# A change to a kernel

A Trainium2 kernel in raw Bass. Each change is traced through the code before it is run; then its result is given, and at the end why.

## The inputs

From the reference program:

~~~python
D_MODEL = 1024
BATCH = 1
SEQ = 2048
DEPTH = 2
DEC_BATCH = 8
DEC_SEQ = 1
PAST_LEN = 4096
PAGE_SIZE = 128
HEAD_DIM = 64
GROUP_W = D_MODEL // 4
CONV_W = GROUP_W
CONV_K = 3
RWKV_W = GROUP_W
RWKV_HEADS = RWKV_W // HEAD_DIM
LORA_W = 64
LORA_A = 64
RWKV_SHIFT_W = 3 * RWKV_W + LORA_W + LORA_A
MLA_HEADS = GROUP_W // HEAD_DIM
Q_RANK = 256
KV_RANK = 128
NOPE_DIM = 64
ROPE_DIM = 32
V_DIM = HEAD_DIM
MLA_W = MLA_HEADS * V_DIM
N_MEM = 256
MEM_HEADS = 4
MEM_W = MEM_HEADS * HEAD_DIM
D_MIX = CONV_W + RWKV_W + MLA_W + MEM_W
IN_SPLITS = (CONV_W, CONV_W, CONV_W, CONV_W, RWKV_SHIFT_W, RWKV_W, Q_RANK, KV_RANK, ROPE_DIM, MLA_W, MEM_W, MEM_W)
D_IN = 4 * CONV_W + RWKV_SHIFT_W + RWKV_W + Q_RANK + KV_RANK + ROPE_DIM + MLA_W + 2 * MEM_W
RWKV_SPLITS = (RWKV_W, RWKV_W, RWKV_W, LORA_W, LORA_A)
Q_BLOCK = 128
RMS_EPS = 1e-6
LNX_EPS = 64e-5
ROPE_BASE = 10000.0
DECAY_SCALE = 0.6065306597
MLA_SCALE = (NOPE_DIM + ROPE_DIM) ** -0.5
NEG_INF = -1e30
~~~

The reference program's inputs, by name, type and shape:

~~~text
x_prompt: float32 [1, 2048, 1024]
x_sample: float32 [8, 1, 1024]
cache_ckv: float32 [2, 320, 128, 128]
cache_krope: float32 [2, 320, 128, 32]
cache_mem_k: float32 [2, 8, 256, 4, 64]
cache_mem_v: float32 [2, 8, 256, 4, 64]
state_conv: float32 [2, 8, 2, 256]
state_rwkv_shift: float32 [2, 8, 896]
state_rwkv: float32 [2, 8, 4, 64, 64]
page_table: int32 [8, 32]
mem_prompt: float32 [1, 256, 1024]
pre_norm_g: float32 [2, 1024]
post_norm_g: float32 [2, 1024]
w_in: float32 [2, 1024, 3360]
w_out: float32 [2, 1024, 1024]
conv_w: float32 [2, 3, 256]
rwkv_mu: float32 [2, 896]
rwkv_w0: float32 [2, 256]
rwkv_w2: float32 [2, 64, 256]
rwkv_a0: float32 [2, 256]
rwkv_a2: float32 [2, 64, 256]
rwkv_k_k: float32 [2, 256]
rwkv_k_a: float32 [2, 256]
rwkv_r_k: float32 [2, 4, 64]
rwkv_lnx_g: float32 [2, 256]
rwkv_lnx_b: float32 [2, 256]
mla_q_norm_g: float32 [2, 256]
mla_w_uq: float32 [2, 256, 384]
mla_kv_norm_g: float32 [2, 128]
mla_w_uk: float32 [2, 128, 4, 64]
mla_w_uv: float32 [2, 128, 4, 64]
mem_norm_g: float32 [2, 1024]
w_mem_k: float32 [2, 1024, 256]
w_mem_v: float32 [2, 1024, 256]
~~~

## The kernel

This version passes the check below. Parts that the changes do not touch are left out, as marked.

~~~python
from contextlib import ExitStack
import concourse.bass as bass
import numpy as np
from concourse import mybir
F32 = mybir.dt.float32
BF16 = mybir.dt.bfloat16
I32 = mybir.dt.int32
ALU = mybir.AluOpType
ACT = mybir.ActivationFunctionType
AX = mybir.AxisListType.X
MULT, ADD, SUB, POW, MAX, MIN = ALU.mult, ALU.add, ALU.subtract, ALU.pow, ALU.max, ALU.min
P = 128
# ... lines 13 to 17 left out
T = 256
# ... lines 19 to 22 left out
NH = 4
PAST, PAGE, NPHYS = 4096, 128, 320
NPG = PAST // PAGE
R, RD, NOPE = 128, 32, 64
# ... lines 27 to 52 left out
CONSTS = [("ident", 128), ("bones", 128), ("ones", 128), ("mgram", 192), ("m1t", 64), ("mlev", 6 * 64),
# ... lines 54 to 62 left out
def constants():
# ... lines 64 to 73 left out
    lev = [(lr // (2 * w) == lq // (2 * w)) & (lr % (2 * w) >= w) & (lq % (2 * w) < w) for w in (1, 2, 4, 8, 16, 32)]
    put("m1t", ((lq // 2 == lr // 2) & (lq % 2 == 1) & (lr % 2 == 0)) * 1.0)
    put("mlev", np.concatenate(lev, 1) * 1.0)
    put("id64", (r % 64 == np.arange(64)[None, :]) * 1.0)
    put("scan", np.broadcast_to((np.arange(T) % C != 0)[None, :] * 1.0, (P, T)))
# ... lines 79 to 83 left out
def rope_tables():
    half = RD // 2
    inv = np.power(np.float32(10000.0), (-np.arange(half, dtype=np.float32) / np.float32(half)))
# ... lines 87 to 107 left out
    def at(self, it, k):
        return it * self.n + (k + self.base)
def build_program(nc, a):
    ctx = ExitStack()
    with ctx:
# ... lines 113 to 157 left out
        XX = sb("XX", [P, NH, 2, P])
# ... lines 159 to 174 left out
        PP = [ctx.enter_context(nc.psum_tensor(f"bank{i}", [P, 512], F32)) for i in range(8)]
# ... lines 176 to 181 left out
        An = [flat3(OO)[:, i * 256:(i + 1) * 256].rearrange("p (h t) -> p h t", h=NH) for i in (0, 1)]
        Om = [flat3(OO)[:, i * 256:(i + 1) * 256].rearrange("p (h t) -> p h t", h=NH) for i in (2, 3)]
# ... lines 184 to 189 left out
        Qs = [flat4(PT)[:, i * 256:(i + 1) * 256].rearrange("p (h t) -> p h t", h=NH) for i in range(2)]
        XI = [flat4(XX)[:, i * 512:(i + 1) * 512].rearrange("p (k h t) -> p k h t", k=2, h=NH) for i in range(2)]
# ... lines 192 to 240 left out
        mlev = K("mlev").rearrange("p (a q) -> p a q", a=6)
        def bc(ap, shape):
            return ap.broadcast_to(shape)
# ... lines 244 to 308 left out
        s_qrd = sig("inverse_first_read", 10)
        s_xx = sig("inverse_second_product", 10)
        s_xxr = sig("inverse_updated", 10)
# ... lines 312 to 402 left out
        def _(sp):
# ... lines 404 to 408 left out
            for l in range(L):
# ... lines 410 to 444 left out
                put(postg[:, :], a["post_norm_g"][sl, :].broadcast_to([P, D]))
# ... lines 446 to 557 left out
        def _(pe):
            def mm(out, lhsT, rhs, start=True, stop=True):
                return pe.matmul(out, lhsT, rhs, start=start, stop=stop, skip_group_check=True)
# ... lines 561 to 613 left out
            def rest(B, n):
                for s in range(B.steps, B.steps + n):
                    if s < 16:
                        tile(B, 17 + s // 8, s % 8, s % 8 + 1)
                    elif s < 24:
                        h, t = (s - 16) // 2, s % 2
                        if s % 4 == 0:
                            pe.wait_ge(s_qn.h, s_qn.at(B.it, 1))
                            pe.wait_ge(s_pa.h, s_pa.at(B.ip, 18 + h // 2))
                        q = mm(PP[6 + h // 2][:, (h % 2) * T:(h % 2 + 1) * T], wuq[:, t, h, :], qd[:, t, :], t == 0, t == 1)
                        if s % 4 == 3:
                            q.then_inc(s_qp.h, 1)
                    elif s < 28:
                        h = s - 24
                        if h == 0:
                            pe.wait_ge(s_qpr.h, s_qpr.at(B.it, 1))
                        q = mm(PP[6][64 * (h % 2):64 * (h % 2) + 64, (h // 2) * T:(h // 2 + 1) * T], wukn[:, h * NOPE:(h + 1) * NOPE], ckr[:, :])
                        if h == 3:
                            q.then_inc(s_ql.h, 1)
                    elif s < 32:
                        j = (s - 28) // 2
                        if s == 28:
                            pe.wait_ge(s_qpr.h, s_qpr.at(B.it, 2))
                            pe.wait_ge(s_krr.h, s_krr.at(B.it, 1))
                        if s % 2 == 0:
                            tr(PP[7][:, j * P:(j + 1) * P], ckr[:, j * P:(j + 1) * P], P)
                        else:
                            q = tr(PP[7][:, T + j * RD:T + (j + 1) * RD], krr[:, j * P:(j + 1) * P], RD)
                        if s == 31:
                            q.then_inc(s_kr.h, 1)
                    elif s < 34:
                        if s == 32:
                            pe.wait_ge(s_qla.h, s_qla.at(B.it, 1))
                        q = mm(PP[6][:, (s - 32) * T:(s - 31) * T], ckr[:, (s - 32) * P:(s - 31) * P], wuv[:, :])
                        if s == 33:
                            q.then_inc(s_kr.h, 1)
                    else:
                        tile(B, 19 + (s - 34) // 8, (s - 34) % 8, (s - 34) % 8 + 1)
                B.steps += n
# ... lines 653 to 670 left out
                mm(halves(6, B.n), bones, T2[:, :, 0:B.n]).then_inc(s_sqd.h, 1)
            def latent_norms(B):
                pe.wait_ge(s_sq.h, s_sq.at(B.it, 2))
                mm(PP[7][:, 0:B.n], ones, sqn[:, 0, 0:B.n])
                mm(PP[7][:, T:T + B.n], ones, sqn[:, 1, 0:B.n], True, False)
                mm(PP[7][:, T:T + B.n], ones, sqn[:, 2, 0:B.n], False, True).then_inc(s_sqd.h, 1)
            def bonus(B):
                pe.wait_ge(s_sq.h, s_sq.at(B.it, 3))
                mm(halves(3 if B.prompt else 6, B.n), bones, T2[:, :, 0:B.n]).then_inc(s_sqd.h, 1)
            def queries(B):
                n = B.n
                pe.wait_ge(s_qn.h, s_qn.at(B.it, 1))
                pe.wait_ge(s_lor.h, s_lor.at(B.it, 1))
                for h in range(NH):
                    for t in range(2):
                        last = mm(PP[4 + h // 2][:, (h % 2) * T:(h % 2) * T + n], wuq[:, t, h, :],
                                  qd[:, t, 0:n], t == 0, t == 1)
                last.then_inc(s_qp.h, 2)
            def latent_queries(B):
                n = B.n
                pe.wait_ge(s_bor.h, s_bor.at(B.it, 1))
                pe.wait_ge(s_qpr.h, s_qpr.at(B.it, 2))
                pe.wait_ge(s_qlr.h, s_qlr.at(B.l, 1))
                for h in range(NH):
                    last = mm(PP[4 + h // 2][:, (h % 2) * T:(h % 2) * T + n], wukT[:, h, :], Q96[0:NOPE, h, 0:n])
                last.then_inc(s_ql.h, 1)
            def latents(B):
                w = min(B.n, P)
                pe.wait_ge(s_qla.h, s_qla.at(B.it, 1))
                pe.wait_ge(s_krr.h, s_krr.at(B.it, 1))
                for j in range(B.tiles):
                    tr(PP[5][0:w, j * P:j * P + P], ckr[:, j * P:j * P + w], P)
                    last = tr(PP[6][0:w, j * RD:(j + 1) * RD], krr[:, j * P:j * P + w], RD)
                last.then_inc(s_kr.h, 2)
            def rwkv_chunks(B):
                ip = B.ip
                pe.wait_ge(s_pa.h, s_pa.at(ip, 15))
                bonus(B)
                pe.wait_ge(s_rt.h, s_rt.at(B.it, 1))
                def natural(j):
                    if j:
                        pe.wait_ge(s_ntr.h, s_ntr.at(ip, 2))
                        pe.wait_ge(s_anr.h, s_anr.at(ip, 1))
                    for p in range(2):
                        for i, src in enumerate((pr[:, 4 + p, 1 + j * P:1 + (j + 1) * P], Kt[:, p, j * P:(j + 1) * P],
                                                 Bp[:, p, j * P:(j + 1) * P])):
                            tr(PP[4 + p][:, i * P:(i + 1) * P], src, P)
                    for p in range(2):
                        for c in range(2):
                            for h in range(2):
                                o = 3 * P + p * 64
                                last = mm(PP[4 + h][half(c), o:o + 64], KR[half(h), p, j, 0, half(c)], Bp[half(h), p, tok(j, c)])
# ... lines 723 to 728 stand in the diff
                    for p in range(2):
                        for col, src in ((0, Bp), (P, Kt)):
                            for c in range(2):
                                for h in range(2):
                                    last = mm(PP[2 * j + h][half(c), p * T + col:p * T + col + P], src[half(h), p, tok(j, c)],
                                              KR[half(h), p, j, :, half(c)])
                    last.then_inc(s_gr.h, 1)
                def first_product(lev, j):
                    pe.wait_ge(s_om.h, s_om.at(ip, lev * 2 + j + 1))
                    if lev == 0:
                        pe.wait_ge(s_gm.h, s_gm.at(ip, j + 1))
# ... lines 740 to 748 stand in the diff
                    for j in range(2):
                        for p in range(2):
                            for h in range(2):
                                for c in range(2):
                                    o = T + j * P + p * 64
                                    mm(PP[1 + 2 * h][half(c), o:o + 64], gram[j][half(c), 2 * p + h, 1, :],
                                       nats[j][half(c), p, 0, half(h)], j == 0 and p == 0, False)
                def second_product(lev, j):
# ... lines 757 to 770 stand in the diff
                rest(B, 4)
                pe.wait_ge(s_bor.h, s_bor.at(B.it, 1))
                grams(1)
                rest(B, 4)
                natural(1)
                rest(B, 12)
                for lev in range(5):
                    first_product(lev, 0)
                    first_product(lev, 1)
                    if lev == 0:
                        values_of_chunks()
                    rest(B, 3)
                    second_product(lev, 0)
                    second_product(lev, 1)
                    rest(B, 3)
                for j in range(2):
                    for c in range(2):
                        n = j * 2 + c
                        if n == 0:
                            pe.wait_ge(s_xxr.h, s_xxr.at(ip, 9))
                        else:
                            pe.wait_ge(s_sur.h, s_sur.at(ip, n))
                        for p in range(2):
                            for h in range(2):
                                o = T + j * P + p * 64
                                last = mm(PP[1 + 2 * h][half(c), o:o + 64], KR[half(h), p, j, 0, half(c)], BD[half(h), p, :], False, True)
                        last.then_inc(s_x0.h, 1)
                        if n == 1:
                            pe.wait_ge(s_xxr.h, s_xxr.at(ip, 10))
                        if j:
                            pe.wait_ge(s_yr.h, s_yr.at(ip, c + 1))
                        for p in range(2):
                            for h in range(2):
                                mm(PP[4 + c][half(h), p * 64:(p + 1) * 64], BD[half(h), p, :], KR[half(h), p, j, 1, half(c)], p == 0, False)
                        for p in range(2):
                            for h in range(2):
                                mm(PP[2][half(h), p * 64:(p + 1) * 64], nats[j][half(c), p, 1, half(h)], nats[j][half(c), p, 0, half(h)], p == 0, False)
                        rest(B, 2)
                        pe.wait_ge(s_x0r.h, s_x0r.at(ip, n + 1))
                        for p in range(2):
                            for h in range(2):
                                last = mm(PP[0][half(c), p * P + 64 * h:p * P + 64 * h + 64], XI[j][half(c), 0, 2 * p + h, :], X0[half(c), p, half(h)])
                        last.then_inc(s_sa.h, 1)
                        rest(B, 2)
                        pe.wait_ge(s_sar.h, s_sar.at(ip, n + 1))
                        for p in range(2):
                            for h in range(2):
                                last = mm(PP[2][half(h), p * 64:(p + 1) * 64], nats[j][half(c), p, 2, half(h)], SA[half(c), p, half(h)], False, True)
                        last.then_inc(s_su.h, 1)
                        for p in range(2):
                            for h in range(2):
                                o = PP[4 + c][half(h), p * 64:(p + 1) * 64]
                                mm(o, nats[j][half(c), p, 0, half(h)], gram[j][half(c), 2 * p + h, 2, :], False, False)
                                last = mm(o, SA[half(c), p, half(h)], gram[j][half(c), 2 * p + h, 0, :], False, True)
                        last.then_inc(s_y.h, 1)
                        rest(B, 2)
                rest(B, 82 - B.steps)
            def attention(B, l, m, e):
                n0, n = steps_before(l, m, e), 8 * (m + 1)
                def scores(c):
                    _, kc, p, j, h = chunk_of(c, m)
                    w = chunk_width(B, c, m)
                    mm(PP[score_bank(c)][:, 0:w], Q96[:, 2 * p + h, j * P:(j + 1) * P],
                       keysT[:, 2 * p + h, kc * KC:kc * KC + w]).then_inc(s_as.h, 1)
                def turn(c):
                    pe.wait_ge(s_ae.h, n0 + c + 1)
                    if c >= 2:
                        pe.wait_ge(s_ar[chunk_of(c - 2, m)[4]].h, n0 // 2 + copies_of(c - 2, m) + 1)
                    for i in range(chunk_width(B, c, m) // P):
                        last = tr(PP[2 + c % 2][:, i * P:(i + 1) * P], Sm[:, c % 2, i * P:(i + 1) * P], P)
                    last.then_inc(s_at.h, 1)
                def values(x):
                    c = (2 * (x // (m + 1)) + 1) * (m + 1) + x % (m + 1)
                    _, kc, p, j, _ = chunk_of(c, m)
                    pe.wait_ge(s_ar[0].h, n0 // 2 + x + 1)
                    pe.wait_ge(s_ar[1].h, n0 // 2 + x + 1)
                    even, odd = PTe[(2 * p + j) % 2][x % (m + 1)], PTo[x % 4]
                    k = chunk_width(B, c, m) // P
                    o = slice((2 * p + j) * P, (2 * p + j + 1) * P)
                    for i in range(k):
                        first, final = x % (m + 1) == 0 and i == 0, x % (m + 1) == m and i == k - 1
                        v = vals[:, kc * 4 + i, 2 * p * HD:(2 * p + 2) * HD]
                        mm(PP[4][0:HD, o], v[:, 0:HD], even[:, i // 2, i % 2, :], first, final)
                        last = mm(PP[4][HD:P, o], v[:, HD:P], odd[:, i, :], first, final)
                    last.then_inc(s_av.h, 1)
                pe.wait_ge(s_kvd.h, s_kvd.at(B.it, 1))
                pe.wait_ge(s_krt.h, s_krt.at(B.ip, 2))
                pe.wait_ge(s_pa.h, s_pa.at(B.ip, NTILES - 2))
                pe.wait_ge(s_yr.h, s_yr.at(B.ip, 4))
# ... lines 860 to 886 left out
            def memory_scores(B, j):
                J = slice(j * P, (j + 1) * P)
                for h in range(2):
                    q = slice(64 * h, 64 * h + 64)
# ... lines 891 to 975 left out
            def decode(n, slot):
# ... lines 977 to 989 left out
                def rotary(half):
                    if half == 0:
# ... lines 992 to 995 left out
                    for i in range(4):
                        last = tr(PP[6][:, i * P:(i + 1) * P], krg[:, (4 * half + i) * P:(4 * half + i + 1) * P], P)
                    last.then_inc(s_dt.h, 1)
                def scores(half):
                    pe.wait_ge(s_dtr.h, s_dtr.at(n, 10 if half else 5))
                    out = [PP[7][32 * j:32 * j + 32, half * P:(half + 1) * P] for j in range(4)]
# ... lines 1002 to 1004 left out
                    for j in range(4):
                        last = mm(out[j], QRz[:, b, :], krT[half][:, j * P:(j + 1) * P], False, True)
# ... lines 1007 to 1041 left out
                elif slot == 7:
                    pe.wait_ge(s_dsr.h, s_dsr.at(n, 1))
                    for half in range(2):
                        last = tr(PP[6][:, half * P:(half + 1) * P], dS[:, half * P:(half + 1) * P], P)
# ... lines 1046 to 1112 left out
        def _(v):
            def drain():
                v.drain()
            def scalars(ap, n):
                return ap.unsqueeze(2).broadcast_to([ap.shape[0], ap.shape[1], n])
# ... lines 1118 to 1140 left out
            def shift(B, a0, a1, seen):
# ... lines 1142 to 1145 left out
                if B.prompt:
                    v.tensor_copy(halo[:, a0:a1], pr[:, a0:a1, n:n + 1].rearrange("p a o -> p (a o)"))
                    v.tensor_tensor(d, pr[:, a0:a1, 0:n], cur, SUB)
                else:
                    v.tensor_copy(raw[:, a0:a1, :], cur)
                    v.tensor_tensor(d, shs[:, a0:a1, 0:n], cur, SUB)
# ... lines 1152 to 1159 left out
            def rwkv_prepare(B):
# ... lines 1161 to 1181 left out
                if B.prompt:
# ... lines 1183 to 1185 left out
                    last = v.tensor_tensor(T3[:, :, :], Ls[:, :, :], sw[:, :, :], SUB)
# ... lines 1187 to 1268 left out
            def rotary(B, part):
                cos, sin = (cs[NOPE:NOPE + RD, i:i + 1, :].broadcast_to([RD, NH, T]) for i in range(2))
# ... lines 1271 to 1277 left out
                v.tensor_scalar(keysT[NOPE:NOPE + RD, :, bass.ds(B.tok, T)], krr[:, :].unsqueeze(1).broadcast_to([RD, NH, T]), 1.0, None, MULT)\
# ... lines 1279 to 1283 left out
                v.tensor_copy(u[:, :, 0:2], u[:, :, T:T + 2])
                seen_tiles(B, 19)
                v.tensor_tensor(mix[:, 0:2, :], mix[:, 0:2, :], T3[:, :, :], MULT)
                v.wait_ge(s_ge.h, s_ge.at(B.ip, 1))
                v.scalar_tensor_tensor(sw[:, :, :], sw[:, :, :], 1.0, aa[:, :, :], ADD, MULT)
                drain()
                v.scalar_tensor_tensor(mix[:, 0:2, :], mix[:, 0:2, :], 0.5, sw[:, :, :], MULT, MULT)
            def gate(B, i, g):
                x = mix[:, 2 + 2 * i:4 + 2 * i, :]
                v.wait_ge(s_ge.h, s_ge.at(B.ip, i + 2))
                v.scalar_tensor_tensor(x, g[:, :, :], 1.0, x, ADD, MULT)
            def rotate_queries(B):
                n = B.n
                cos, sin = (cs[0:RD, i:i + 1, 0:n].broadcast_to([RD, NH, n]) for i in range(2))
                v.wait_ge(s_qp.h, s_qp.at(B.it, 2))
                tmp, qs = OT[0:RD, :, 0:n], qr[0:RD, :, 0:n]
                for i in range(2):
                    H = slice(2 * i, 2 * i + 2)
                    q = [PP[4 + i][a0:a0 + RD, :].rearrange("p (a t) -> p a t", a=2)[:, :, 0:n] for a0 in (NOPE, NOPE + RD)]
                    v.tensor_tensor(qs[:, H, :], q[0], cos[:, H, :], MULT)
                    v.tensor_tensor(tmp[:, H, :], q[1], sin[:, H, :], MULT)
                drain()
                v.tensor_tensor(qr2[:, :, :], qs, tmp, ADD).then_inc(s_qlr.h, 1)
            def rotate_keys(B):
                n = B.n
                v.wait_ge(s_cs.h, s_cs.at(B.it, 32))
                v.tensor_tensor(krp[:, 0:n], krp[:, 0:n], cs[0:RD, 1, 0:n], MULT)
                v.tensor_tensor(krr[:, 0:n], krr[:, 0:n], cs[0:RD, 0, 0:n], MULT)
                drain()
                v.tensor_tensor(krr[:, 0:n], krr[:, 0:n], krp[:, 0:n], ADD).then_inc(s_krr.h, 1)
            def store_latents(B):
                v.wait_ge(s_kr.h, s_kr.at(B.it, 1))
                v.tensor_copy(st[:, 47:48], st[:, 46:47]).then_inc(s_kvd.h, 1)
                drain()
            def rwkv_chunks(B):
                ip = B.ip
                def level_block(lev, j):
                    if lev:
                        v.wait_ge(s_q.h, s_q.at(ip, (lev - 1) * 2 + j + 1))
                    v.tensor_tensor(Om[j], An[j], mlev[:, lev + 1:lev + 2, :].broadcast_to([P, NH, 64]), MULT).then_inc(s_om.h, 1)
                for j in range(2):
                    v.wait_ge(s_gr.h, s_gr.at(ip, j + 1))
                    for h in range(2):
                        g4 = PP[2 * j + h][:, :].rearrange("p (a k t) -> p a k t", a=2, k=4)
                        v.tensor_tensor(XI[j][:, 0, h:h + 3:2, :], g4[:, :, 0, :], K("m1t").unsqueeze(1).broadcast_to([P, 2, 64]), MULT)
                        last = v.tensor_tensor(gram[j][:, h:h + 3:2, :, :], g4[:, :, 1:4, :],
                                               mgram.unsqueeze(1).broadcast_to([P, 2, 3, 64]), MULT)
                    last.then_inc(s_gm.h, 1)
                    if j == 0:
                        bonus(B)
                    v.wait_ge(s_ntr.h, s_ntr.at(ip, 2 * j + 2))
                    for h in range(2):
# ... lines 1336 to 1342 stand in the diff
                    level_block(0, j)
                    if j == 0:
                        convolution_input(B)
                        latents(B)
                for lev in range(5):
                    if lev < 4:
                        for j in range(2):
                            level_block(lev + 1, j)
                    if lev < 2:
                        convolution(B, lev)
                    elif lev < 4:
                        rotary(B, lev - 2)
                    for j in range(2):
                        v.wait_ge(s_xx.h, s_xx.at(ip, lev * 2 + j + 1))
                        k = 2 if lev < 4 else 1
                        d = PP[4 + j][:, :].rearrange("p (h k t) -> p k h t", h=NH, k=2)[:, 0:k, :, :]
                        v.tensor_tensor(XI[j][:, 0:k, :, :], XI[j][:, 0:k, :, :], d, SUB).then_inc(s_xxr.h, 1)
                    drain()
                for j in range(2):
                    for c in range(2):
                        Q = slice(64 * c, 64 * c + 64)
                        n = j * 2 + c
                        t = j * P + c * 64 + 63
                        v.tensor_tensor(Sd[:, :, :], BD[:, :, :], eP[:, :, t:t + 1].broadcast_to([P, 2, HD]), MULT)
                        v.wait_ge(s_x0.h, s_x0.at(ip, n + 1))
                        for h in range(2):
                            o = T + j * P
                            last = v.tensor_copy(X0[Q, :, 64 * h:64 * h + 64], PP[1 + 2 * h][Q, o:o + P].rearrange("p (a t) -> p a t", a=2))
                        last.then_inc(s_x0r.h, 1)
                        if n == 1:
                            convolution(B, 2)
                        elif n == 3:
                            gate(B, 0, Ls)
                        v.wait_ge(s_sa.h, s_sa.at(ip, n + 1))
                        v.tensor_scalar(SA[Q, :, :], PP[0][Q, 0:T].rearrange("p (a t) -> p a t", a=2), -1.0, None, MULT).then_inc(s_sar.h, 1)
                        drain()
                        v.wait_ge(s_su.h, s_su.at(ip, n + 1))
                        for p in range(2):
                            last = v.scalar_tensor_tensor(BD[:, p, :], PP[2][:, p * HD:(p + 1) * HD], eP[:, p, t:t + 1], Sd[:, p, :], MULT, ADD)
                        last.then_inc(s_sur.h, 1)
                        drain()
            def centre(B):
                n = B.n
                y = yy[:, :, 0:n]
                v.wait_ge(s_lm.h, s_lm.at(B.it, 1))
                v.scalar_tensor_tensor(y, halves(2, n), -1.0 / HD, y, MULT, ADD)
                drain()
                if B.prompt:
                    v.wait_ge(s_av.h, pairs_done(B) + s_av.base)
                v.tensor_tensor(T2[:, :, 0:n], y, y, MULT).then_inc(s_lc.h, 1)
            def variance(B):
                n = B.n
                v.wait_ge(s_lv.h, s_lv.at(B.it, 1))
                v.tensor_scalar(T1[:, :, 0:n], halves(2, n), 1.0 / HD, LN_EPS, MULT, ADD).then_inc(s_rw.h, 1)
            def rwkv_finish(B):
                n = B.n
                y, t = yy[:, :, 0:n], T1[:, :, 0:n]
                v.wait_ge(s_rd.h, s_rd.at(B.it, 2))
                v.reciprocal(t, t)
                drain()
                v.tensor_tensor(y, y, t, MULT)
                drain()
                for p in range(2):
                    v.tensor_scalar(yy[:, p, 0:n], yy[:, p, 0:n], V("lg", p), V("lb", p), MULT, ADD)
                drain()
                v.tensor_tensor(y, y, bon[:, :, 0:n], ADD)
                drain()
                v.scalar_tensor_tensor(mx(B)[:, 2:4, 0:n], mx(B)[:, 2:4, 0:n], 0.5, y, MULT, MULT).then_inc(s_lvr.h, 1)
            def attention(B, l, m, e):
                n0, n = steps_before(l, m, e), 8 * (m + 1)
                def masked_max(c):
                    row, kc, _, _, _ = chunk_of(c, m)
# ... lines 1415 to 1466 left out
            def residual(B):
# ... lines 1468 to 1470 left out
                for j in range(B.tiles):
# ... lines 1472 to 1477 left out
                    for i in range(2):
                        q = slice(i * 512, (i + 1) * 512)
# ... lines 1480 to 1487 left out
            def spread(vec3, sig_out, l, i):
# ... lines 1489 to 1491 left out
                for a_ in range(2):
                    last = v.tensor_tensor(e4[:, :, a_, :], vec3[:, a_, :].unsqueeze(2).broadcast_to([P, NS, 64]),
                                           K("id64").unsqueeze(1).broadcast_to([P, NS, 64]), MULT)
                last.then_inc(sig_out.h, 1)
            def sample_rwkv(l):
# ... lines 1497 to 1501 left out
                for i in range(5):
# ... lines 1503 to 1505 left out
                    for q in range(2):
# ... lines 1507 to 1516 left out
                        elif i == 2:
                            v.tensor_tensor(w_, rows, scalars(sab[:, 8 * q:8 * q + 8], 64), MULT)
                            drain()
                            v.tensor_tensor(SD[:, 8 * q:8 * q + 8, :], SD[:, 8 * q:8 * q + 8, :], w_, SUB)
                        elif i == 3:
                            for b in range(4):
                                vb = pr[:, 4:6, 1 + 4 * q + b:2 + 4 * q + b].broadcast_to([P, 2, 64])
# ... lines 1524 to 1536 left out
            def sample_queries(l):
# ... lines 1538 to 1540 left out
                v.tensor_tensor(f(T1f[:, 0:32]), ql[:, :, 0:n], ckr[:, 0:n].unsqueeze(1).broadcast_to([P, NH, n]), MULT)
                v.tensor_tensor(f(T3f[0:RD, 0:32]), qr2[:, :, 0:n], krr[:, 0:n].unsqueeze(1).broadcast_to([RD, NH, n]), MULT)\
# ... lines 1543 to 1549 left out
            def decode_operands(n):
                b = n % NS
                v.tensor_copy(QLd, ql[:, :, b].unsqueeze(1).broadcast_to([P, 4, NH]))
                v.tensor_tensor(X0[:, :, :], smq[:, :, b:b + 1].broadcast_to([P, 2, P]), ident.unsqueeze(1).broadcast_to([P, 2, P]), MULT)\
                    .then_inc(s_qe.h, 1)
            def decode_memory_scores(n):
                v.wait_ge(s_dml.h, s_dml.at(n, 32))
                v.wait_ge(s_qbr.h, s_qbr.at(n, 1))
                v.tensor_tensor(dmt, dmk[:, :, :], flat3(SA).unsqueeze(1).broadcast_to([P, 2, 256]), MULT)
# ... lines 1559 to 1569 left out
            def decode_shift(n):
# ... lines 1571 to 1577 left out
                v.tensor_tensor(sd[:, 32:36], sns[:, b, :], PP[7][:, 400:404], SUB)
                v.tensor_tensor(sd[:, 40:48].rearrange("p (t h) -> p t h", t=2), sd[:, 64:72].rearrange("p (t h) -> p t h", t=2),
                                PP[7][:, 404:408].unsqueeze(1).broadcast_to([P, 2, NH]), SUB).then_inc(s_dm2.h, 1)
            def decode_finish(n):
# ... lines 1582 to 1584 left out
                v.tensor_tensor(fin[:, 4:8], sd[:, 48:52], sck[:, b:b + 1].broadcast_to([P, NH]), MULT)
# ... lines 1586 to 1594 left out
            def sample_memory(l):
                v.reciprocal(msum[:, :, :, :].rearrange("p b a h -> p (b a h)"), msum[:, :, :, :].rearrange("p b a h -> p (b a h)"))
                drain()
                for h in range(2):
                    H = slice(64 * h, 64 * h + 64)
# ... lines 1600 to 1701 left out
        def _(act):
# ... lines 1703 to 1709 left out
            for l in range(L):
# ... lines 1711 to 1739 left out
                def tile_cols(j):
                    return slice(j * P, (j + 1) * P)
                def take_tile(B, t, o):
# ... lines 1743 to 1745 left out
                    if B.ns:
                        act.activation(sproj[0:f, t, :], PP[bank][0:f, T:T + NS], ACT.Copy)
                    if f == 64:
                        act.activation(krp[:, :], PP[bank][RD:2 * RD, 0:T], ACT.Copy)
                    act.activation(o, PP[bank][0:o.shape[0], 0:T], ACT.Copy).then_inc(s_pa.h, 1)
                def begin(B):
# ... lines 1752 to 1754 left out
                    def take(name):
                        for t, (g, i, c, f) in enumerate(TILES):
# ... lines 1757 to 1768 left out
                            else:
                                if f == 64:
                                    act.activation(krp[:, 0:n], sproj[RD:2 * RD, t, :], ACT.Copy)
                                act.activation(o, sproj[0:o.shape[0], t, :], ACT.Copy).then_inc(s_pas.h, 1)
# ... lines 1773 to 1798 left out
                    else:
                        last = act.activation(eN[:, :, 0:n], Ls[:, :, 0:n], ACT.Copy)
# ... lines 1801 to 1809 left out
                    for i in range(2):
                        last = act.activation(Q96[0:NOPE, 2 * i:2 * i + 2, 0:n], halves(4 + i, n, NOPE), ACT.Copy)
                    last.then_inc(s_qpr.h, 2)
                    act.wait_ge(s_ql.h, s_ql.at(it, 1))
                    for i in range(2):
                        last = act.activation(ql[:, 2 * i:2 * i + 2, :], halves(4 + i, n), ACT.Copy)
# ... lines 1816 to 1819 left out
                    act.activation(cko[0:n, :], PP[5][0:n, 0:P], ACT.Copy)
                    act.activation(kro[0:n, 0, :], PP[6][0:n, 0:RD], ACT.Copy).then_inc(s_coe.h, 1)
# ... lines 1822 to 1824 left out
                def decode(n, t):
                    def keys(g, order):
                        act.wait_ge(s_dt.h, s_dt.at(n, order))
                        act.activation(kTs[g % 4], PP[4 + g % 2][:, :], ACT.Copy).then_inc(s_dtr.h, 1)
                    def rotary(half, order):
                        act.wait_ge(s_dt.h, s_dt.at(n, order))
                        act.activation(krT[half], PP[6][:, :], ACT.Copy).then_inc(s_dtr.h, 1)
# ... lines 1832 to 1837 left out
                    elif t == 3:
                        rotary(0, 5)
                        act.wait_ge(s_qb.h, s_qb.at(n, 1))
                        act.activation(flat3(SA), PP[7][:, 0:256], ACT.Copy).then_inc(s_qbr.h, 1)
# ... lines 1842 to 1845 left out
                        rotary(1, 8)
                        keys(6, 9)
                        keys(7, 10)
                    elif t == 6:
                        act.wait_ge(s_ds.h, s_ds.at(n, 2))
                        act.activation(dS, PP[7][:, 0:2 * P], ACT.Copy).then_inc(s_dsr.h, 1)
                    elif t == 9:
                        act.wait_ge(s_dm2.h, s_dm2.at(n, 1))
                        sc = PP[6][:, 0:2 * P].rearrange("p (g x) -> p g x", x=32)
                        pb = Pb.rearrange("p (g c h) -> p g c h", g=8, h=NH)
                        for h in range(NH):
                            act.activation(pb[:, :, :, h], sc[:, :, h:16:NH], ACT.Exp, bias=sd[:, 28 + h:29 + h], scale=MLA_SCALE,
                                           accum_out=sd[:, 52 + h:53 + h])
                        act.activation(sd[:, 48:52], sd[:, 32:36], ACT.Exp, scale=MLA_SCALE)
                        act.activation(sd[:, 56:64], sd[:, 40:48], ACT.Exp, scale=MEM_SCALE).then_inc(s_dxe.h, 1)
                    elif t == 10:
                        act.wait_ge(s_dv.h, s_dv.at(n, 1))
                        for j in range(4):
                            last = act.activation(dav4[32 * j:32 * j + NH, :], PP[7][32 * j:32 * j + NH, 256:384], ACT.Copy)
                        last.then_inc(s_dvc.h, 1)
                def finish(B):
                    it, w = B.ot, min(B.n, P)
                    act.wait_ge(s_wou.h, s_wou.at(it, KD))
                    for j in range(B.tiles):
                        for i in range(2):
                            last = act.activation(junk[0:w, (2 * j + i) * 512:(2 * j + i + 1) * 512], PP[4 + 2 * j + i][0:w, :], ACT.Square,
                                                  accum_out=st[0:w, 8 + 2 * j + i:9 + 2 * j + i])
                    last.then_inc(s_os.h, 1)
                    if not B.prompt:
                        act.wait_ge(s_of.h, s_of.at(it, 1))
                        act.dma_start(xres[sn, S:S + NS, :].rearrange("a p d -> p (a d)"), xin[0:NS, 0, :]).then_inc(s_od.h, 16)
                def variance_root(B):
                    act.wait_ge(s_rw.h, s_rw.at(B.it, 2))
                    act.activation(T1[:, :, 0:B.n], T1[:, :, 0:B.n], ACT.Sqrt).then_inc(s_rd.h, 1)
                def block(B, m, e):
                    ip = B.ip
                    begin(B)
                    take_tile(B, 15, u[:, 0, 2:2 + T])
                    take_tile(B, 16, u[:, 1, 2:2 + T])
                    def natural(j):
                        act.wait_ge(s_nt.h, s_nt.at(ip, j + 1))
                        for p in range(2):
                            act.activation(nats[j][:, p, :, :], PP[4 + p][:, 0:3 * P].rearrange("p (a t) -> p a t", t=P), ACT.Copy).then_inc(s_ntr.h, 1)
                    def queries(i):
                        act.wait_ge(s_qp.h, s_qp.at(B.it, i + 1))
                        H = slice(2 * i, 2 * i + 2)
                        x = PP[6 + i][:, :].rearrange("p (a t) -> p a t", a=2)
                        act.activation(Q96[0:NOPE, H, :], x[0:NOPE], ACT.Copy)
                        act.activation(qr[NOPE:NOPE + RD, H, :], x[NOPE:NOPE + RD], ACT.Copy)
                        act.activation(Q96[NOPE:NOPE + RD, H, :], x[NOPE + RD:P], ACT.Copy).then_inc(s_qpr.h, 1)
                    def level(lev):
                        for j in range(2):
                            act.wait_ge(s_q.h, s_q.at(ip, lev * 2 + j + 1))
                            if lev:
                                act.wait_ge(s_xx.h, s_xx.at(ip, (lev - 1) * 2 + j + 1))
                            act.activation(Qs[j], PP[2 * j][:, 0:T].rearrange("p (a t) -> p a t", t=64), ACT.Copy).then_inc(s_qrd.h, 1)
                    def rwkv_out(n):
                        act.wait_ge(s_y.h, s_y.at(ip, n + 1))
                        if n == 0:
                            act.wait_ge(s_cv.h, s_cv.at(ip, 1))
                        act.activation(yy[:, :, n * 64:(n + 1) * 64], PP[4 + n % 2][:, 0:P].rearrange("p (a t) -> p a t", a=2), ACT.Copy).then_inc(s_yr.h, 1)
                    def gate(x, g):
                        act.drain()
                        act.activation(g[:, :, :], x, ACT.Tanh, scale=0.5).then_inc(s_ge.h, 1)
                    natural(0)
                    take_tile(B, 17, mix[:, 0, :])
                    natural(1)
                    take_tile(B, 18, mix[:, 1, :])
                    if B.block == 1:
                        act.wait_ge(s_sts.h, s_sts.at(l, s_sts.n))
                    queries(0)
                    level(0)
                    queries(1)
                    level(1)
                    act.wait_ge(s_ql.h, s_ql.at(B.it, 1))
                    for h in range(2):
                        last = act.activation(keysT[0:NOPE, h:h + 3:2, bass.ds(B.tok, T)],
                                              PP[6][64 * h:64 * h + 64, :].rearrange("p (a t) -> p a t", a=2), ACT.Copy)
                    last.then_inc(s_qla.h, 1)
                    act.wait_ge(s_kr.h, s_kr.at(B.it, 1))
                    act.wait_ge(s_co.h, s_co.at(B.it, 0))
                    act.activation(ckvN, PP[7][:, 0:T].rearrange("p (a t) -> p a t", a=2), ACT.Copy)
                    act.activation(kro[:, :, :], PP[7][:, T:T + 2 * RD].rearrange("p (a t) -> p a t", a=2), ACT.Copy).then_inc(s_krt.h, 1)
                    act.wait_ge(s_krt.h, s_krt.at(ip, 1))
                    for out, src in ((a["ckv"], ckvN), (a["krope"], kro[:, :, :])):
                        act.dma_start(out[sl, bass.ds(B.tok, T), :].rearrange("a (t p) c -> p (a t) c", p=P), src).then_inc(s_co.h, 16)
                    level(2)
                    act.wait_ge(s_kr.h, s_kr.at(B.it, 2))
                    act.activation(vals[:, bass.ds(B.block * 2, 2), :], PP[6][:, :].rearrange("p (a t) -> p a t", a=2), ACT.Copy).then_inc(s_krt.h, 1)
                    level(3)
                    take_tile(B, 19, aa[:, 0, :])
                    level(4)
                    take_tile(B, 20, aa[:, 1, :])
                    gate(aa[:, :, :], sw)
                    if B.turns:
                        sum_squares(B.px + 1)
                    rwkv_out(0)
                    take_tile(B, 21, mix[:, 2, :])
                    rwkv_out(1)
                    take_tile(B, 22, mix[:, 3, :])
                    gate(mix[:, 2:4, :], Ls)
                    rwkv_out(2)
                    if B.turns:
                        act.wait_ge(s_sur.h, s_sur.at(ip, 2))
                        normalise(B.px + 1, 0)
                    rwkv_out(3)
                    take_tile(B, 23, mix[:, 4, :])
                    take_tile(B, 24, mix[:, 5, :])
                    gate(mix[:, 4:6, :], Kt)
                    n0 = steps_before(l, m, e)
                    def probs(c):
# ... lines 1957 to 1963 left out
                    def take(c):
# ... lines 1965 to 1967 left out
                        if h:
                            if x >= 4:
                                act.wait_ge(s_av.h, n0 // 2 + x - 3 + s_av.base)
                            act.activation(PTo[x % 4][:, 0:k, :], PP[2 + c % 2][:, 0:k * P].rearrange("p (a t) -> p a t", a=k), ACT.Copy)\
# ... lines 1972 to 1976 left out
                        if k == 1:
                            last = act.activation(o[:, 0, 0, :], PP[2 + c % 2][:, 0:P], ACT.Copy)
                        elif k == 3:
                            act.activation(o[:, 0, :, :], q[:, 0:2, :], ACT.Copy)
                            last = act.activation(o[:, 1, 0, :], q[:, 2, :], ACT.Copy)
                        else:
                            last = act.activation(o[:, 0:k // 2, :, :], q.rearrange("p (a b) t -> p a b t", b=2), ACT.Copy)
# ... lines 1984 to 1997 left out
                    for j in range(2):
                        act.wait_ge(s_mt.h, s_mt.at(ip, j + 1))
                        for q in range(2):
                            last = act.activation(PTm[j][:, q, :, :], PP[6 * j + q][:, :].rearrange("p (a t) -> p a t", a=4), ACT.Copy)
# ... lines 2002 to 2036 left out
                take_h(px, 0, slice(T, T + NS), 2)
# ... lines 2038 to 2046 left out
        def _(pool):
# ... lines 2048 to 2059 left out
            def root(want, done, it, n, ap, k=1):
                pool.wait_ge(want.h, want.at(it, n))
                half = mhalf[0:ap.shape[0], :]
                if len(ap.shape) == 3:
                    half = half.unsqueeze(2)
                pool.tensor_tensor(ap, ap, half.broadcast_to(list(ap.shape)), POW).then_inc(done.h, k)
# ... lines 2066 to 2140 left out
~~~

## The check

Each version is built for the chip and then run in the instruction-level simulator with its race detector on. The run must end, and the outputs must be finite and agree with the reference within bounds. A version can fail by a data race, a semaphore race, a deadlock, NaN or inf, wrong values, a read of memory that it has not written, or a refusal by the build. The simulator fills memory that was never written with NaN and refuses most reads of bytes that still belong to an earlier tile. The race detector takes semaphore waits and drains, with what follows from them, as order. Queue order serves between TensorE's matmuls and transposes, except in the row-tile case below; on another engine it does not order a compute instruction's write after an earlier compute instruction's read, whatever the distance. It also counts as data races, when nothing orders them, two engines on one PSUM bank and 32-partition quadrant, reads included; two matmuls from different row tiles of one tiling mode into one bank and quadrant; and two Pool instructions in which different Q7 cores both read or both write the same 16 partitions, the cores being counted from each operand's start partition. A wait on an engine's compute instruction covers its earlier compute instructions. Most reads of SBUF or PSUM bytes last written under another tensor's name are refused, padding included.

## Change 1, to the kernel above

~~~diff
--- before.py
+++ after.py
@@ -723,6 +723,8 @@
                     last.then_inc(s_nt.h, 1)
                 def half(i):
                     return slice(64 * i, 64 * i + 64)
+                def crossed(q, c):
+                    return 1 - c if q >= 2 else c
                 def tok(j, c):
                     return slice(j * P + 64 * c, j * P + 64 * c + 64)
                 def grams(j):
@@ -740,9 +742,9 @@
                         pe.wait_ge(s_grr.h, s_grr.at(ip, j + 1))
                     else:
                         pe.wait_ge(s_xxr.h, s_xxr.at(ip, (lev - 1) * 2 + j + 1))
-                    for q in range(NH):
+                    for q in (0, 2, 1, 3):
                         for c in range(2):
-                            last = mm(PP[2 * j][half(c), q * 64:(q + 1) * 64], Om[j][half(c), q, :], XI[j][half(c), 0, q, :])
+                            last = mm(PP[2 * j][half(crossed(q, c)), q * 64:(q + 1) * 64], Om[j][half(c), q, :], XI[j][half(c), 0, q, :])
                     last.then_inc(s_q.h, 1)
                 def values_of_chunks():
                     pe.wait_ge(s_ntr.h, s_ntr.at(ip, 4))
@@ -757,14 +759,16 @@
                     pe.wait_ge(s_qrd.h, s_qrd.at(ip, lev * 2 + j + 1))
                     if lev == 0:
                         pe.wait_ge(s_anr.h, s_anr.at(ip, j + 1))
-                    for q in range(NH):
-                        for c in range(2):
-                            o = PP[4 + j][half(c), q * P:(q + 1) * P]
-                            last = mm(o[:, 0:64], XI[j][half(c), 1, q, :], Qs[j][half(c), q, :])
+                    for pair in ((0, 2), (1, 3)):
+                        for q in pair:
+                            for c in range(2):
+                                x = half(crossed(q, c))
+                                last = mm(PP[4 + j][half(c), q * P:q * P + 64], XI[j][x, 1, q, :], Qs[j][x, q, :])
                         if lev < 4:
-                            for c in range(2):
-                                o = PP[4 + j][half(c), q * P:(q + 1) * P]
-                                last = mm(o[:, 64:P], Qs[j][half(c), q, :], XI[j][half(c), 1, q, :])
+                            for q in pair:
+                                for c in range(2):
+                                    x = half(crossed(q, c))
+                                    last = mm(PP[4 + j][x, q * P + 64:(q + 1) * P], Qs[j][x, q, :], XI[j][x, 1, q, :])
                     last.then_inc(s_xx.h, 1)
                 natural(0)
                 grams(0)
@@ -1336,7 +1340,10 @@
                         last = v.tensor_copy(An[j][:, h:h + 3:2, :], PP[4 + h][:, 3 * P:4 * P].rearrange("p (a t) -> p a t", a=2))
                     last.then_inc(s_anr.h, 1)
                     drain()
-                    v.tensor_tensor(XI[j][:, 1, :, :], An[j], mlev[:, 0:1, :].broadcast_to([P, NH, 64]), MULT)
+                    v.tensor_tensor(XI[j][:, 1, 0:2, :], An[j][:, 0:2, :], mlev[:, 0:1, :].broadcast_to([P, 2, 64]), MULT)
+                    for c in range(2):
+                        Q, X = slice(64 * c, 64 * c + 64), slice(64 - 64 * c, 128 - 64 * c)
+                        v.tensor_tensor(XI[j][X, 1, 2:4, :], An[j][Q, 2:4, :], mlev[Q, 0:1, :].broadcast_to([64, 2, 64]), MULT)
                     drain()
                     xi = XI[j].rearrange("p k h t -> p (k h) t")
                     v.tensor_tensor(xi, K("id64").unsqueeze(1).broadcast_to([P, 2 * NH, 64]), xi, SUB).then_inc(s_grr.h, 1)
~~~

### Trace

**Step 1. The hunks in order.**
- Hunk 1 adds `crossed(q, c)`, which gives c for q = 0, 1 and 1 - c for q = 2, 3. It touches no memory.
- Hunk 2, `first_product`: loop order becomes q = 0, 2, 1, 3, and the output half in bank `PP[2 * j]` becomes `half(crossed(q, c))`. Operands `Om[j]`, `XI[j][..., 0, ...]` and the increment of `s_q` stay.
- Hunk 3, `second_product`: heads are taken in pairs (0, 2), (1, 3). Operands `XI[j][x, 1, q, :]` and `Qs[j][x, q, :]` come from the crossed half. Bank `PP[4 + j]` gets its k = 0 block in `half(c)` and its k = 1 block in `x`. `s_xx` stays.
- Hunk 4, VectorE: the single masked write of `XI[j][:, 1, :, :]` becomes one write for heads 0-1 and two half-swapping writes for heads 2-3.

**Step 2. Name use and the helper.** `crossed` is defined in PE's `rwkv_chunks` beside `half`, before either product is called. crossed(0,0)=0, crossed(1,1)=1, crossed(2,0)=1, crossed(2,1)=0, crossed(3,0)=1, crossed(3,1)=0. Both users are closures in that scope, so the name resolves.

**Step 3. VectorE writes of hunk 4.** Is each operand legal and is every byte of `XI[j][:, 1]` written?
- c = 0: Q = 0:64, X = 64:128; `XI[j][64:128, 1, 2:4, :]` takes `An[j][0:64, 2:4, :]` times `mlev[0:64, 0:1, :]`.
- c = 1: Q = 64:128, X = slice(0, 64); the reverse.
- Heads 0-1 are written over 128 partitions. The three writes cover [128, 4, 64] exactly, without overlap.

In each instruction the two SBUF inputs start in the same partition quadrant (0 and 0, or 64 and 64). Only the output starts elsewhere, and the Trainium skill's page on VectorE makes different input quadrants, not a moved output, the hang condition. The copies into `An` come before a `drain()`, and another `drain()` stands before `xi` is read. The subtraction from `K("id64")` is per partition with pattern r % 64, identical in both halves, so swapped halves get the same identity. This hunk holds.

**Step 4. Do the values follow the swap?** Take q = 2, c = 0.
- `first_product` contracts `Om[j][0:64, 2, :]` with `XI[j][0:64, 0, 2, :]` and writes `PP[2j][64:128, 128:192]`.
- ScalarE's `level` copies `PP[2 * j][:, 0:T]` to `Qs[j]` without moving partitions, so the block sits in `Qs[j][64:128, 2, :]`.
- `second_product`, c = 0: x = half(1) = 64:128. It reads `XI[j][64:128, 1, 2, :]`, where hunk 4 put chunk 0's block, and `Qs[j][64:128, 2, :]`. The output is `PP[4+j][0:64, 256:320]`, which is the home of `XI[j][0:64, 0, 2, :]`.
- The k = 1 output goes to `PP[4+j][64:128, 320:384]`, the home of `XI[j][64:128, 1, 2, :]`.

VectorE's update subtracts `PP[4 + j]` from `XI[j][:, 0:k]` partition by partition, so both blocks meet their own bytes. As arithmetic the layout agrees. At lev = 4 only k = 0 is written and `k = 1` selects only that part. The final use, `XI[j][half(c), 0, ...]`, reads k = 0, which was never swapped.

**Step 5. Semaphore counts.** `first_product` still ends in one `last.then_inc(s_q.h, 1)`. `second_product` ends in one `s_xx` increment: at lev = 4 `last` is the k = 0 matmul of q = 3, otherwise the k = 1 matmul of q = 3. The new last `first_product` matmul is q = 3, c = 1. Counts do not change.

**Step 6. Row tiles in `first_product`.** The operands' start partition sets the row tile and the output's start partition the column tile. Each matmul has K = 64 and M = 64, so all are in one tiling mode. With j = 0, bank 0, the issue order is:
- q 0, c 0: rows 0, output partitions 0:64, columns 0:64
- q 0, c 1: rows 64, output 64:128, columns 0:64
- q 2, c 0: rows 0, output 64:128, columns 128:192
- q 2, c 1: rows 64, output 0:64, columns 128:192
- then q 1 and q 3 likewise.

Partitions 0:64 of bank 0 therefore receive writes from row tile 0 (q 0, c 0) and row tile 64 (q 2, c 1). Partitions 64:128 receive both too (q 0, c 1 from 64; q 2, c 0 from 0). Before the change, `half(c)` stood on both sides, so each half of the bank had one row tile only.

Could the disjoint columns save it? The Trainium skill's PSUM page states that different row tiles may not access the same bank at the same time, and reports that two TensorE writes from different row tiles into one bank and quadrant collide; it names bank × quadrant, not address, as the unit. Could queue order save it? The stated check excepts row tiles from queue order. Could a wait lie between? `first_product` has its waits (`s_om`, then `s_gm` and `s_grr`, or `s_xxr`) before the loop; inside the four-head loop there is only `last = mm(...)`, and `mm` issues one matmul with no wait. Nothing orders these writes.

The first such pair is met at lev = 0, j = 0: q 2, c 0 against q 0, c 1 in bank 0, partitions 64:128. The pair is there on every schedule.

**Step 7. The same question in `second_product`.** Bank `PP[4 + j]`, j = 0, bank 4. q 0, c 0: rows 0 to partitions 0:64. q 2, c 0: x = 64:128, so rows 64 to partitions 0:64. No wait lies between, so bank 4 shows the same conflict. The k = 1 block keeps row and column halves equal: q 2, c 0 reads rows 64 and writes 64:128. That still meets k = 0 of q 2, c 1, which reads rows 0 and writes 64:128.

**Step 8. Does the untouched code order its own cross-row writes?** `grams` sends row tile h to bank `PP[2 * j + h]`, so a bank has one row tile. In the state chain, `PP[4 + c]` takes `BD[half(h)]` and later `nats[j][half(c)]`, but waits on `s_x0r` and `s_sar` stand between, and each follows a later PE increment that VectorE waited for. There the row-tile change has a semaphore path. The new loops have none.

**Step 9. Weighing.** Values, operand legality, coverage and counts hold. The fault is the unordered pair of row tiles in one bank and quadrant, certain by program text in every `first_product` call, and repeated in `second_product`. No build rule on the printed lines refuses it earlier: each row and column start is 0 or 64. The forecast is that the race detector reports a PSUM data race at the first `first_product`.

Verdict before the run: it fails with a data race (chance of passing: 4 in 100).

### Result

The version failed with a data race.

~~~text
PsumBankConflict: PSUM bank conflict (core 0): PE WRITE(bank0) and the earlier PE WRITE(bank0) both use PSUM bank 0, partitions 64-95, and nothing orders them: the earlier instruction is PE instruction #301 and engine PE is only synchronized with PE instructions through #273. PSUM collision: two Tensor Engine matmuls from different row tiles (stationary operands at SBUF partitions 64 and 0, tiling mode 64x64) write the same PSUM bank quadrant (partitions 64-127 and 64-127) without ordering. The PE array runs different row tiles of one tiling mode concurrently; on trn2 this is NRT error 1004 (PSUM_COLLISION) at 4 or more fp32 columns per matmul and silently wrong sums at 1-2 columns.
Prior Instruction I-1481 :  PE Matmult out=[dt.float32@bank0_set+32768:[[512, 64], [1, 64]]] in=[dt.float32@XX_set+65536:[[1024, 64], [1, 64]], dt.float32@OO_set+66048:[[1024, 64], [1, 64]]] start_tensor_calc=True stop_tensor_calc=True tile_size=(64, 64) tile_position=(64, 64) 
Current Instruction I-1482 :  PE Matmult out=[dt.float32@bank0_set+32896:[[512, 64], [1, 64]]] in=[dt.float32@XX_set+128:[[1024, 64], [1, 64]], dt.float32@OO_set+640:[[1024, 64], [1, 64]]] start_tensor_calc=True stop_tensor_calc=True tile_size=(64, 64) tile_position=(0, 64) 
~~~

## Trying a fix

Steps 6 and 7 found it. I-1481, tile (64, 64), is q 0, c 1; I-1482, tile (0, 64), is q 2, c 0. Both write bank0, partitions 64-127. A repair must give straight and crossed heads separate banks, in both products, with readers waiting for both j.

~~~diff
--- before.py
+++ after.py
@@ -739,5 +739,5 @@
                     pe.wait_ge(s_om.h, s_om.at(ip, lev * 2 + j + 1))
                     if lev == 0:
-                        pe.wait_ge(s_gm.h, s_gm.at(ip, j + 1))
+                        pe.wait_ge(s_gm.h, s_gm.at(ip, 2))
                         pe.wait_ge(s_grr.h, s_grr.at(ip, j + 1))
                     else:
@@ -745,5 +745,6 @@
                     for q in (0, 2, 1, 3):
                         for c in range(2):
-                            last = mm(PP[2 * j][half(crossed(q, c)), q * 64:(q + 1) * 64], Om[j][half(c), q, :], XI[j][half(c), 0, q, :])
+                            o = j * P + q % 2 * 64
+                            last = mm(PP[q // 2 * 2][half(crossed(q, c)), o:o + 64], Om[j][half(c), q, :], XI[j][half(c), 0, q, :])
                     last.then_inc(s_q.h, 1)
                 def values_of_chunks():
@@ -764,10 +765,12 @@
                             for c in range(2):
                                 x = half(crossed(q, c))
-                                last = mm(PP[4 + j][half(c), q * P:q * P + 64], XI[j][x, 1, q, :], Qs[j][x, q, :])
+                                o = j * T + q % 2 * P
+                                last = mm(PP[4 + q // 2][half(c), o:o + 64], XI[j][x, 1, q, :], Qs[j][x, q, :])
                         if lev < 4:
                             for q in pair:
                                 for c in range(2):
                                     x = half(crossed(q, c))
-                                    last = mm(PP[4 + j][x, q * P + 64:(q + 1) * P], Qs[j][x, q, :], XI[j][x, 1, q, :])
+                                    o = j * T + q % 2 * P + 64
+                                    last = mm(PP[4 + q // 2][half(c), o:o + 64], Qs[j][x, q, :], XI[j][x, 1, q, :])
                     last.then_inc(s_xx.h, 1)
                 natural(0)
@@ -792,5 +795,5 @@
                         n = j * 2 + c
                         if n == 0:
-                            pe.wait_ge(s_xxr.h, s_xxr.at(ip, 9))
+                            pe.wait_ge(s_xxr.h, s_xxr.at(ip, 10))
                         else:
                             pe.wait_ge(s_sur.h, s_sur.at(ip, n))
@@ -1361,8 +1364,14 @@
                         rotary(B, lev - 2)
                     for j in range(2):
-                        v.wait_ge(s_xx.h, s_xx.at(ip, lev * 2 + j + 1))
+                        v.wait_ge(s_xx.h, s_xx.at(ip, lev * 2 + 2))
                         k = 2 if lev < 4 else 1
-                        d = PP[4 + j][:, :].rearrange("p (h k t) -> p k h t", h=NH, k=2)[:, 0:k, :, :]
-                        v.tensor_tensor(XI[j][:, 0:k, :, :], XI[j][:, 0:k, :, :], d, SUB).then_inc(s_xxr.h, 1)
+                        d, e = [PP[4 + i][:, j * T:(j + 1) * T].rearrange("p (h k t) -> p k h t", h=2, k=2) for i in range(2)]
+                        v.tensor_tensor(XI[j][:, 0:k, 0:2, :], XI[j][:, 0:k, 0:2, :], d[:, 0:k, :, :], SUB)
+                        last = v.tensor_tensor(XI[j][:, 0, 2:4, :], XI[j][:, 0, 2:4, :], e[:, 0, :, :], SUB)
+                        if lev < 4:
+                            for c in range(2):
+                                Q, X = slice(64 * c, 64 * c + 64), slice(64 - 64 * c, 128 - 64 * c)
+                                last = v.tensor_tensor(XI[j][X, 1, 2:4, :], XI[j][X, 1, 2:4, :], e[Q, 1, :, :], SUB)
+                        last.then_inc(s_xxr.h, 1)
                     drain()
                 for j in range(2):
@@ -1903,8 +1912,10 @@
                     def level(lev):
                         for j in range(2):
-                            act.wait_ge(s_q.h, s_q.at(ip, lev * 2 + j + 1))
+                            act.wait_ge(s_q.h, s_q.at(ip, lev * 2 + 2))
                             if lev:
                                 act.wait_ge(s_xx.h, s_xx.at(ip, (lev - 1) * 2 + j + 1))
-                            act.activation(Qs[j], PP[2 * j][:, 0:T].rearrange("p (a t) -> p a t", t=64), ACT.Copy).then_inc(s_qrd.h, 1)
+                            for i in range(2):
+                                last = act.activation(Qs[j][:, 2 * i:2 * i + 2, :], PP[2 * i][:, j * P:(j + 1) * P].rearrange("p (a t) -> p a t", t=64), ACT.Copy)
+                            last.then_inc(s_qrd.h, 1)
                     def rwkv_out(n):
                         act.wait_ge(s_y.h, s_y.at(ip, n + 1))
~~~

Banks 0 and 4 now take only straight heads, banks 2 and 5 only crossed ones, so each bank half has one row tile per product. Both j fill the same columns in total. Increment counts stay; waits for both j keep ScalarE and VectorE off banks being written, and none needs later PE work. The main risk is the VectorE update reading PSUM from the other half; `rotate_queries` already mixes partition starts that way. Chance of passing: 86 in 100.

The patched version passed the check.

The run confirms that the patched version passes; it was not run on a chip. The patch cures the fault. The cause's "A repair must give" is too strong: a wait between the row tiles also orders them, and "waiting for both j" follows only from this bank layout. ScalarE's copies into `Qs` and VectorE's update of `XI` give up handling j 0 while j 1 is still being multiplied; `level_block` keeps its wait for one j. PE now also waits for both j on `s_gm` at level 0 and on `s_xxr` at n = 0. No hunk was tested alone.

## Why change 1 failed

The deciding rule comes from the check and the Trainium skill's PSUM page: different row tiles of one tiling mode need ordering on one bank and quadrant, and disjoint columns do not supply it.

A chip would be harmed: the page measured error 1004 at 4 or more fp32 columns, and these matmuls write 64.

The trace in hindsight. The forecast was right, by the right cause. Step 6 decided it, naming "q 2, c 0 against q 0, c 1 in bank 0, partitions 64:128".

Step 8 is false in "each follows a later PE increment that VectorE waited for". `s_x0` is incremented before the `BD` matmuls into `PP[4 + c]`, so `s_x0r` does not cover them. Only `s_sa`, incremented after them, does, through `s_sar`; the step's conclusion stands on that wait alone.

Step 7's conflict in bank 4 holds by the code, but the run stopped before it. The patched version lacks it: `PP[4]` takes straight heads and `PP[5]` crossed ones. The result does not settle step 4's value trace for the failing version, because the patched version also sends the crossed k = 1 blocks to the other half and brings them back in VectorE's update.

To carry over. When a change moves matmul operands or outputs to other partitions or banks, list the stationary start partition beside each output bank and quadrant: two row tiles of one tiling mode meeting there need an ordering between them, such as a semaphore wait, or else separate banks or quadrants, even at disjoint columns.
